# A change to a kernel

A Trainium2 kernel in raw Bass. Each change is traced through the code before it is run; then its result is given, and at the end why.

## The inputs

From the reference program:

~~~python
D_MODEL = 2048
BATCH = 1
SEQ = 256
DEPTH = 1
HEAD_DIM = 128
N_HEADS = 4
BRANCH_WIDTH = N_HEADS * HEAD_DIM
N_BRANCHES = 4
DIFF_DIM = HEAD_DIM // 2
IDX_HEADS = 16
IDX_DIM = 64
TOPK_MAX = 256
DILATED_CONFIGS = ((128, 1), (512, 4), (2048, 16))
N_BUCKETS = 32
MAX_DISTANCE = 2048
BLOCK_Q = 128
RMS_EPS = 1e-6
N_BIAS_HEADS = 3 * N_HEADS
QKV_COLS = 3 * BRANCH_WIDTH
IN_SIZES = (N_BRANCHES * BRANCH_WIDTH, N_BRANCHES * D_MODEL, QKV_COLS, IDX_HEADS * IDX_DIM,
            IDX_DIM, IDX_HEADS, QKV_COLS, N_HEADS, QKV_COLS, QKV_COLS)
IN_OFFSETS = tuple(int(o) for o in np.cumsum(IN_SIZES)[:-1])
N_IN = int(sum(IN_SIZES))
MIX_WIDTH = D_MODEL
GROUP_WIDTH = MIX_WIDTH // 4
N_HEADS_PER_MIXER = GROUP_WIDTH // HEAD_DIM
CHUNK = 128
SHORT_CONV = 3
CONFORMER_CONV = 31
POOL_WINDOWS = (2, 4, 8, 16)
POOL_GROUP = GROUP_WIDTH // len(POOL_WINDOWS)
D_FF = ((8 * D_MODEL // 3 + 255) // 256) * 256
PLE_DIM = 256
EPS = 1e-6
A_COLS = 2 * GROUP_WIDTH
def setup_inputs(seed=0):
    out = dict(first_inputs(seed))
    for name, value in second_inputs(seed + 1).items():
        if name != "x":
            out[name + "_2"] = value
    return out
def setup_inputs(seed=0):
    import zlib
    import numpy as np
    out = dict(_drawn_inputs(seed))
    spreads = {}
    factors = {'diff_lk1': 5.892,
     'diff_lq2': 6.225,
     'diff_subln_w': 3.534,
     'sgu_ln_g_2': 6.134,
     'sgu_ln_b_2': 33.152,
     'sgu_b_2': 4.474,
     'cf_conv_b_2': 5.005,
     'cf_ln_g_2': 3.726,
     'cf_ln_b_2': 8.0,
     'norm_ple_g_2': 34.9,
     'pool_scale_2': 3.158,
     'norm_ffn_g_2': 3.449}
    for name, (base, spread) in spreads.items():
        noise = np.random.default_rng([zlib.crc32(name.encode()), seed]).standard_normal(out[name].shape)
        drawn = base * np.exp(spread * noise) if base else spread * noise
        out[name] = jnp.asarray(drawn.astype(out[name].dtype))
    for name, factor in factors.items():
        out[name] = (out[name] * factor).astype(out[name].dtype)
    return out
~~~

## The kernel

This version passes the check below. Parts that the changes do not touch are left out, as marked.

~~~python
from contextlib import ExitStack
import numpy as np
import concourse.bass as bass
from concourse import mybir
F32 = mybir.dt.float32
F32R = mybir.dt.float32r
I32 = mybir.dt.int32
ACT = mybir.ActivationFunctionType
ALU = mybir.AluOpType
AX = mybir.AxisListType
NEG = -1.0e30
TAKEN = -3.0e38
EPS = 1e-6
R = 5
H = 4
# ... lines 16 to 18 left out
UNIT = 2048
# ... lines 20 to 24 left out
def rows(t, n):
    return bass.AP(t.tensor, t.offset, [[0, 128], [1, n]])
# ... lines 27 to 30 left out
def c4(ap):
    return ap.rearrange("p (c t) -> p c t", c=4)
class Group:
    def __init__(self, number, name, kind, W, cols, parts, first):
        self.number, self.name, self.kind, self.W, self.cols, self.parts = number, name, kind, W, cols, parts
        self.first, self.last = first, first + len(parts) - 1
        self.by_act = name[0] in ("narrow", "qi", "v", "q", "gate", "v2", "scc", "proj", "ple")
        self.freed = 0
K16 = [[(4 * q + k, 4 * q + k) for k in range(4)] for q in range(4)]
MIX_ORDER = (0, 3, 2, 1)
def plan(A):
    groups, units = [], []
# ... lines 43 to 83 left out
    freed = {True: 0, False: 0}
    for g in groups:
        freed[g.by_act] += 1
        g.freed = freed[g.by_act]
    return groups, units
def build_hybrid(nc, A, C, out, scratch):
    with ExitStack() as ctx:
        def sem(name):
            return ctx.enter_context(nc.semaphore(name))
        def sb(name, shape, dt=F32, where=None):
            return (where or ctx).enter_context(nc.sbuf_tensor(name, shape, dt))
        hi = [sb(f"hi{i}", [128, UNIT], F32R) for i in range(H)]
        raw, lo = [], []
# ... lines 97 to 100 left out
        XH = sb("XH", [128, 16, 256], F32R)
        XL = sb("XL", [128, 16, 256], F32R)
# ... lines 103 to 105 left out
        TR = sb("TR", [128, 256])
# ... lines 107 to 111 left out
        def small(n):
            nsm[0] += n
            assert nsm[0] <= 440
            return SM[:, nsm[0] - n:nsm[0]]
        ONE = TR[:, 128:256]
# ... lines 117 to 121 left out
        with ExitStack() as p1:
# ... lines 123 to 129 left out
            QI = sb("QI", [128, 8, 256], F32, p1)
# ... lines 131 to 147 left out
        with ExitStack() as p2:
            MH = sb("MH", [128, 16, 256], F32R, p2)
            ML = sb("ML", [128, 16, 256], F32R, p2)
            X = sb("X", [128, 2, 2048], F32, p2)
            FW = sb("FW", [128, 2048], F32, p2)
        with ExitStack() as p3:
            HP = sb("HP", [128, 4, 288], F32, p3)
            CA = sb("CA", [128, 4, 256], F32, p3)
            CB = sb("CB", [128, 4, 256], F32, p3)
            ST = sb("ST", [128, 3, 256], F32, p3)
            B = sb("B", [128, 4, 1024], F32, p3)
            sb("pad", [128, 1024 * 8 - 1152 - 2048 - 768 - 4096], F32, p3)
            sb("Xagain", [128, 2, 2048], F32, p3)
            B4 = sb("B4", [128, 1088], F32, p3)
            B5 = sb("B5", [128, 1088], F32, p3)
            SW = sb("SW", [128, 4, 128], F32, p3)
# ... lines 164 to 170 stand in the diff
            THF = sb("THF", [128, 1024], F32, p4)
            PP = sb("PP", [128, 2, 256], F32, p4)
            PH = sb("PH", [128, 2, 256], F32R, p4)
            PL = sb("PL", [128, 2, 256], F32R, p4)
            sb("pad4", [128, 8192 - 3072 - 1536], F32, p4)
            sb("Xlast", [128, 2, 2048], F32, p4)
            PJ = sb("PJ", [128, 2, 2048], F32, p4)
        with ExitStack() as p5:
            FG = sb("FG", [128, 2048], F32, p5)
# ... lines 180 to 185 left out
        psA = ctx.enter_context(nc.psum_tensor("psA", [128, 2, 1024], F32))
        psB = ctx.enter_context(nc.psum_tensor("psB", [128, 2, 1024], F32))
        L = [psB[:, 0, 0:384], psB[:, 0, 512:896]]
        PT = psB[:, 1, 0:384]
        OB = psB[:, 1, 512:768]
        JK = psB[:, 0, 0:512]
        quads = [c4(x) for x in (psA[:, 0, :], psA[:, 1, :], psB[:, 0, :], psB[:, 1, :])]
        SPREAD = psB[:, 1, 0:64].rearrange("p (t c) -> p t c", t=2)
        FB, ssp, NW, rx, w0 = small(4), small(4), small(16), small(2), small(2)
        rh, rw, rq, rd, rback = small(2), small(2), small(2), small(2), small(2)
        SUB, lam, pr, s2 = small(1), small(1), small(2), small(2)
        WI, FF, m8 = small(32), small(8), small(16)
# ... lines 198 to 204 stand in the diff
        WI2 = WI.rearrange("p (t c) -> p t c", t=2)
        ls2 = ls.rearrange("p (t c) -> p t c", t=2)
        raw_landed = [sem(f"raw_landed{i}") for i in range(R)]
        hi_made, lo_made, unit_done = sem("hi_made"), sem("lo_made"), sem("unit_done")
        first_landed = [sem(f"first_landed{i}") for i in range(4)]
        first_high, first_low = sem("first_high"), sem("first_low")
        bank_act, bank_dve = sem("bank_act"), sem("bank_dve")
        act_step, dve_step = sem("act_step"), sem("dve_step")
        x_landed = [sem(f"x_landed{i}") for i in range(4)]
        id_landed, vr_landed, rb_landed, oh_landed, fc_landed = [sem(n + "_landed") for n in ("id", "vr", "rb", "oh", "fc")]
        rb_filled, zeros_made, squares_made, rx_made = sem("rb_filled"), sem("zeros_made"), sem("squares_made"), sem("rx_made")
        rd_made, rx_spread, rx_copied, ki_made = sem("rd_made"), sem("rx_spread"), sem("rx_copied"), sem("ki_made")
        nw_turned, nw_made, x_turned, xh_made, xl_made = [sem(n) for n in ("nw_turned", "nw_made", "x_turned", "xh_made", "xl_made")]
        vec_turned, vec_made, sub_made = sem("vec_turned"), sem("vec_made"), sem("sub_made")
        bias_dotted, bias_made, bias_out, bt_landed = [sem(n) for n in ("bias_dotted", "bias_made", "bias_out", "bt_landed")]
        z_tanh = sem("z_tanh")
        spread_done, wi_made, ff_made = sem("spread_done"), sem("wi_made"), sem("ff_made")
        lam_dot, lam_exp = sem("lam_dot"), sem("lam_exp")
        index_dotted, relu_made, index_added = sem("index_dotted"), sem("relu_made"), sem("index_added")
        softlog_made, ls_made, cum_dotted, cq_made = [sem(n) for n in ("softlog_made", "ls_made", "cum_dotted", "cq_made")]
        lsb_made, cum2_dotted, nm_made = sem("lsb_made"), sem("cum2_dotted"), sem("nm_made")
        logits_dotted, logits_read, max_made, exp_made = [sem(n) for n in ("logits_dotted", "logits_read", "max_made", "exp_made")]
        probs_turned, probs_copied, comb_made = sem("probs_turned"), sem("probs_copied"), sem("comb_made")
        values_dotted, heads_read, subsq_made, diff_scaled = [sem(n) for n in ("values_dotted", "heads_read", "subsq_made", "diff_scaled")]
        flip_turned, flip_high, flip_low = sem("flip_turned"), sem("flip_high"), sem("flip_low")
        merged_made, fw_landed = sem("merged_made"), sem("fw_landed")
        xr_landed = [sem(f"xr_landed{i}") for i in range(4)]
        ss1_made, h_made, ss2_made, ss3_made, ss4_made, ss5_made = [sem(n) for n in (
            "ss1_made", "h_made", "ss2_made", "ss3_made", "ss4_made", "ss5_made")]
        srd_made, sb_dotted, sb_made = sem("srd_made"), sem("sb_dotted"), sem("sb_made")
        ln_landed, bs_landed, pw_landed, sw_landed = [sem(n + "_landed") for n in ("ln", "bs", "pw", "sw")]
        sw_turned, sw_made = sem("sw_turned"), sem("sw_made")
        cf_tanh, conv_taps, cm_dotted, cm_made, ca_centered, cv_squared = [sem(n) for n in (
            "cf_tanh", "conv_taps", "cm_dotted", "cm_made", "ca_centered", "cv_squared")]
        var_dotted, ca_normed, cn_tanh, cn_made = [sem(n) for n in ("var_dotted", "ca_normed", "cn_tanh", "cn_made")]
        gelu_sq, gelu_in, gelu_th = sem("gelu_sq"), sem("gelu_in"), sem("gelu_th")
        sgu_mean, sgu_sq, sgu_scale, sgu_norm, sgu_v_made = [sem(n) for n in (
            "sgu_mean", "sgu_sq", "sgu_scale", "sgu_norm", "sgu_v_made")]
        spatial_dotted, sgu_made, pool_ready, pool_dotted = [sem(n) for n in (
            "spatial_dotted", "sgu_made", "pool_ready", "pool_dotted")]
        mix_high, mix_low, short_taps = sem("mix_high"), sem("mix_low"), sem("short_taps")
        ffn_scales, p_landed, p_turned, ph_made, pt_made = [sem(n) for n in (
# ... lines 247 to 253 stand in the diff
        landed, total_landed = [], [0] * R
        for u, (g, _) in enumerate(units):
            total_landed[u % R] += 0 if u == 0 else 32 if g.kind == "narrow" or not isinstance(g.cols, (int, type(None))) else 16
            landed.append(total_landed[u % R])
        def freed(name):
            return named[name].freed
        def done(name):
            return named[name].last + 1
        def bank(g):
            return psA[:, g.number % 2, :]
        MERGED, FIRST, SECOND, HIDDEN, THIRD = 4, 8, 12, 16, 27
# ... lines 265 to 269 left out
        MERGE = {95 + 20 * f: f for f in range(4)}
        TURN1 = {160 + 4 * f: f for f in range(4)}
        TURN2 = {208 + 4 * f: f for f in range(4)}
        TURN3 = {347 + 3 * f: f for f in range(4)}
# ... lines 274 to 279 stand in the diff
            return [(h, c) for h in range(4) for c in range(2)] if b == 2 else [(h, 0) for h in range(4)]
        def turn_of(b, i):
            if b == 2:
                return ((i - 3) // 2, 2) if i in (3, 5, 7, 9) else None
# ... lines 284 to 296 left out
        outv = out[0].rearrange("(t p) n -> p t n", p=128)
        xv = A["x"][0].rearrange("(t p) n -> p t n", p=128)
        def sync_program(e):
            def input_half(c):
                for t in range(2):
                    s = slice(1024 * c, 1024 * c + 1024)
                    e.dma_start(X0[:, t, s], A["x"][0, 128 * t:128 * t + 128, s]).then_inc(x_landed[2 * t + c], 16)
            input_half(0)
# ... lines 305 to 315 stand in the diff
                places = [(g.cols, 512)] if isinstance(g.cols, int) else [(c, 256) for c in g.cols or ()]
                if g.kind == "narrow":
                    places = [(12800, 80), (14416, 4)]
                width = sum(n for _, n in places)
                dst = raw[slot][:, 0:nk * width].rearrange("p (k n) -> p k n", k=nk)
                if u >= R:
                    e.wait_ge(unit_done, u - R + 1)
                at = 0
# ... lines 324 to 334 stand in the diff
                             (VR[72:76, :], vec("cf_ln_b_2")), (VR[76:80, :], vec("pool_scale_2")),
                             (VR[80:81, :], A["diff_subln_w"]),
                             (VR[81:93, :], A["sc_conv_w_2"].rearrange("a j (r c) -> (a j r) c", c=128)),
                             (CR[:, :], A["cf_conv_w_2"].rearrange("a j (r c) -> (a j r) c", c=128)),
# ... lines 339 to 341 left out
            e.dma_start(RB[0:32, :], A["rel_bias"]).then_inc(rb_landed, 16)
            for dst, src in ((OH[0:33, :, :], C["c_oh"]), (CM[:, :], C["c_cm"]), (FB, rows(A["fox_b_f"], 4)),
                             (LQ[:, 0:64], rows(A["diff_lq1"], 64)), (LQ[:, 64:128], rows(A["diff_lk1"], 64)),
# ... lines 345 to 353 left out
            for f in range(4):
                e.dma_start(cols(f), xv[:, :, 512 * f:512 * f + 512]).then_inc(xr_landed[f], 16)
                if f == 0:
                    e.dma_start(FW[:, :], rows(A["final_norm_w"], 2048)).then_inc(fw_landed, 16)
            e.wait_ge(unit_done, done(("out", 3)))
# ... lines 359 to 365 stand in the diff
            e.wait_ge(unit_done, done(("out2", 3)))
            e.dma_start(PP[:, :, :], A["p_2"][0, 0].rearrange("(t p) c -> p t c", p=128)).then_inc(p_landed, 16)
            e.wait_ge(unit_done, done(("down", 11)))
            e.dma_start(FG[:, :], rows(A["final_norm_g_2"], 2048)).then_inc(fg_landed, 16)
        def tensor_program(e):
            def three(dst, A2, B2, first, last):
                e.matmul(dst, A2[0], B2[0], start=first, stop=False, skip_group_check=True)
                e.matmul(dst, A2[0], B2[1], start=False, stop=False, skip_group_check=True)
                return e.matmul(dst, A2[1], B2[0], start=False, stop=last, skip_group_check=True)
# ... lines 375 to 382 left out
            def await_operand(g, i):
# ... lines 384 to 388 left out
                elif name == "branch":
                    e.wait_ge(flip_low, n % 4 + 1)
                elif name == "out":
                    e.wait_ge(flip_low, MERGED + i + 1)
                elif name in ("cf", "v2", "u2", "zd", "scc", "sch", "bg"):
                    e.wait_ge(flip_low, FIRST + i + 1)
                elif name == "out2":
                    e.wait_ge(mix_low, i + 1)
                elif name in ("fg", "fu"):
                    e.wait_ge(flip_low, SECOND + i + 1)
                elif name == "down":
                    e.wait_ge(flip_low, HIDDEN + 4 * (n // 4) + i + 1)
                elif name == "proj":
                    e.wait_ge(pt_made, 1)
                else:
                    e.wait_ge(flip_low, THIRD + i + 1)
            def unit(u):
                g, i = units[u]
                hh, ll, ps = hi[u % H], lo[u % R], bank(g)
                AH, AL = operand(g.name[0])
                part = g.parts[i]
                if u:
                    e.wait_ge(lo_made, u + 1)
                await_operand(g, i)
                if i == 0 and g.number >= 2:
                    before = groups[g.number - 2]
                    e.wait_ge(bank_act if before.by_act else bank_dve, before.freed)
                for j, (_, kb) in enumerate(part):
                    first = i == 0 and j == 0
# ... lines 418 to 420 left out
                    elif u == 0:
                        e.wait_ge(lo_made, 1)
                    if g.kind == "narrow":
                        c = slice(84 * j, 84 * j + 84)
                        x = three(ps[0:84, 0:256], (hh[:, c], ll[:, c]), (AH[:, kb, :], AL[:, kb, :]), first, last)
                    elif g.kind == "N":
                        c = slice(512 * j, 512 * j + 512)
                        for t in range(2):
                            s = slice(128 * t, 128 * t + 128)
                            x = three(ps[:, 512 * t:512 * t + 512], (AH[:, kb, s], AL[:, kb, s]), (hh[:, c], ll[:, c]), first, last)
                    else:
                        for c in range(4):
                            s = slice(512 * j + 128 * c, 512 * j + 128 * c + 128)
# ... lines 434 to 439 stand in the diff
                    for t in range(2):
                        x = e.transpose(ps[:, k, 128 * t:128 * t + 128], src(t, k), ID[:, :])
                x.then_inc(flip_turned, 1)
            def turn_x(half):
# ... lines 444 to 453 left out
            def vectors():
# ... lines 455 to 457 left out
                e.transpose(psB[:, 1, 512:636], CR[:, :], ID[0:124, 0:124]).then_inc(vec_turned, 1)
            def biases():
# ... lines 460 to 463 left out
                e.matmul(psB[0:4, 0, 512:896], RB[:, 8:12], OH[0:33, 1, :], start=True, stop=True).then_inc(bias_dotted, 1)
            def spread():
                e.wait_ge(bank_act, freed(("narrow", 0)))
# ... lines 467 to 470 left out
                e.matmul(psB[64:128, 0, 0:256], ID[0:64, 0:64], KI[0:64, :], start=True, stop=True).then_inc(spread_done, 1)
            def index_head(h):
                o, b, i = 64 * (h % 2), h // 2, h % 2
                if h == 0:
                    e.wait_ge(bank_act, freed(("qi", 1)))
# ... lines 476 to 479 left out
                e.matmul(L[i][:, 256:384], QI[o:o + 64, b, 0:128], KI[o:o + 64, 0:128], start=True, stop=True).then_inc(index_dotted, 1)
# ... lines 481 to 496 left out
            def attend(b, i):
# ... lines 498 to 526 left out
                if i < len(jobs(b)):
# ... lines 528 to 530 left out
                    if i == 0:
                        e.wait_ge(bank_act, freed(("q", b)))
                        e.wait_ge(bank_dve, freed(("k", b)))
                    if i < 2 and b == 0:
                        e.wait_ge(nm_made, 4)
                    elif i < 2:
                        e.wait_ge(flip_low, b)
# ... lines 538 to 548 left out
            def merge(f):
                src = MG[f % 2].rearrange("p (t n) -> p t n", t=2)
                e.wait_ge(merged_made, f + 1)
                e.wait_ge(flip_low, MERGED + f)
                flip(lambda t, k: src[:, t, 128 * k:128 * k + 128], 1)
            def turn_h(n, f):
                e.wait_ge(flip_low, n)
                flip(lambda t, k: X[:, t, 512 * f + 128 * k:512 * f + 128 * k + 128], 1)
            def spatial():
# ... lines 558 to 570 stand in the diff
                    x = e.matmul(dst, ONE, src[:, c, :], start=c == 0, stop=c == 3)
                x.then_inc(counted, 1)
            def side(u):
                if u == 1:
                    turn_x(1)
                if u == 6:
# ... lines 577 to 579 left out
                    e.matmul(psB[:, 0, 0:256], ONE, RD[:, :], start=True, stop=True).then_inc(rx_spread, 1)
# ... lines 581 to 596 left out
                if u == 172:
                    e.wait_ge(srd_made, 1)
                    e.wait_ge(ss2_made, 4)
                    e.matmul(psB[:, 0, 0:256], ONE, ST[:, 0, :], start=True, stop=True).then_inc(sb_dotted, 1)
# ... lines 601 to 613 left out
                if u == 197:
# ... lines 615 to 617 left out
                    e.wait_ge(sgu_made, 1)
# ... lines 619 to 624 left out
                if u in TURN2:
                    e.wait_ge(bank_dve, freed(("out2", TURN2[u])))
# ... lines 627 to 635 left out
                if u in TURNH:
                    j = TURNH[u]
                    e.wait_ge(bank_dve, freed(("fu", j)))
                    e.wait_ge(flip_low, HIDDEN + j)
                    flip(lambda t, k: HB[:, t, 128 * k:128 * k + 128], 1)
                if u in TURN3:
                    e.wait_ge(bank_dve, freed(("down", 8 + TURN3[u])))
                    turn_h(THIRD + TURN3[u], TURN3[u])
            e.wait_ge(zeros_made, 1)
            for _ in range(WARM):
                e.matmul(psA[:, 0, 0:256], QI[:, 0, 0:128], QI[:, 0, :], start=True, stop=True)
# ... lines 647 to 657 stand in the diff
                steps[0] += 1
                x.then_inc(act_step, 1)
                e.wait_ge(act_step, steps[0])
            def split(u):
                g, i = units[u]
                m = 672 if g.kind == "narrow" else 512 * len(g.parts[i])
                e.wait_ge(raw_landed[u % R], landed[u])
                if u >= H:
                    e.wait_ge(unit_done, u - H + 1)
                e.activation(hi[u % H][:, 0:m], raw[u % R][:, 0:m], ACT.Copy).then_inc(hi_made, 1)
            def first_split():
                for k in range(4):
                    s = slice(512 * k, 512 * k + 512)
                    e.wait_ge(first_landed[k], 16)
                    e.activation(hi[0][:, s], raw[0][:, s], ACT.Copy).then_inc(first_high if k < 3 else hi_made, 1)
            def high(n, dst, pair, scale):
                ps = c4(psB[:, pair, :])
                e.wait_ge(flip_turned, n + 1)
                if isinstance(scale, float):
                    e.activation(dst, ps, ACT.Copy, scale=scale).then_inc(flip_high, 1)
# ... lines 678 to 681 left out
            def squares(f, src, dst, made):
                fs = slice(512 * f, 512 * f + 512)
                if f:
                    e.wait_ge(made, f)
                finish(e.activation(JK, src[:, 0, fs], ACT.Square, accum_out=dst[:, f:f + 1]))
                e.activation(JK, src[:, 1, fs], ACT.Square, accum_out=dst[:, 4 + f:5 + f]).then_inc(made, 1)
            def input_squares(half):
                for t in range(2):
                    n = 2 * half + t
                    e.wait_ge(x_landed[2 * t + half], 16)
                    if n:
                        e.wait_ge(squares_made, n)
                    e.activation(flat(YN[:, :, :]), X0[:, t, 1024 * half:1024 * half + 1024], ACT.Square,
                                 accum_out=ssp[:, 2 * t + half:2 * t + half + 1]).then_inc(squares_made, 1)
            def turn_x(f):
# ... lines 697 to 704 stand in the diff
                    hs = slice(128 * h, 128 * h + 128)
                    e.wait_ge(values_dotted, HEAD0[b] + h + 1)
                    if h == 0:
                        e.wait_ge(flip_turned, 2)
                    for t in range(2):
                        ob = OB[:, 128 * t:128 * t + 128]
                        e.activation(YN[:, t, hs], ob, ACT.Copy)
                        if h or t:
                            e.wait_ge(subsq_made, 2 * h + t)
                        e.activation(JQ, ob, ACT.Square, accum_out=ssd[:, 4 * t + h:4 * t + h + 1]).then_inc(subsq_made, 1)
                turn = turn_of(b, i)
                if turn:
# ... lines 717 to 721 left out
                    e.activation(PS[:, h % 2, :], PT, ACT.Copy).then_inc(probs_copied, 1)
                if i < len(jobs(b)):
# ... lines 724 to 739 left out
                    for a, s in HALVES:
                        m = 2 * i + a
                        e.wait_ge(max_made, 2 * job + a + 1)
                        e.activation(PB[:, at, s], LB[:, k, s], ACT.Exp, bias=nm[:, m:m + 1],
                                     accum_out=sm[:, m:m + 1]).then_inc(exp_made, 1)
# ... lines 745 to 870 left out
            def post(g):
# ... lines 872 to 899 left out
                elif name == "gate":
                    e.wait_ge(unit_done, g.last + 1)
                    e.wait_ge(flip_low, 3 if n == 0 else 4)
                    if n >= 2:
                        e.wait_ge(bank_dve, freed(("branch", n - 2)))
                    e.activation(THG[n % 2][:, 0:512], ps[:, 0:512], ACT.Tanh, scale=rh[:, 0:1])
                    e.activation(THG[n % 2][:, 512:1024], ps[:, 512:1024], ACT.Tanh, scale=rh[:, 1:2]).then_inc(bank_act, 1)
                elif name == "out":
                    e.wait_ge(bank_dve, g.freed)
# ... lines 909 to 913 left out
                elif name == "v2":
                    e.wait_ge(unit_done, g.last + 1)
                    e.wait_ge(srd_made, 1)
                    e.activation(B[:, 0, 0:512], ps[:, 0:512], ACT.Copy, scale=sr[:, 0:1])
                    e.activation(B[:, 0, 512:1024], ps[:, 512:1024], ACT.Copy, scale=sr[:, 1:2]).then_inc(bank_act, 1)
# ... lines 919 to 921 left out
                elif name == "bg":
                    e.wait_ge(bank_dve, g.freed)
                    part_high(c4(B[:, 3, :]), 1, 1.0)
                elif name == "out2":
                    e.wait_ge(bank_dve, g.freed)
                    squares(n, X, ss3, ss3_made)
                elif name == "fg":
                    e.wait_ge(unit_done, g.last + 1)
                    e.wait_ge(ffn_scales, 1)
                    if n:
                        e.wait_ge(bank_dve, freed(("fg", n - 1)))
                    e.activation(THF[:, 0:512], ps[:, 0:512], ACT.Tanh, scale=hr2[:, 0:1])
                    e.activation(THF[:, 512:1024], ps[:, 512:1024], ACT.Tanh, scale=hr2[:, 1:2]).then_inc(fg_tanh, 1)
                elif name == "down" and n >= 8:
                    e.wait_ge(bank_dve, g.freed)
                    squares(n - 8, X, ss4, ss4_made)
# ... lines 938 to 944 stand in the diff
                    if n:
                        e.wait_ge(ple_sum, 2 * n)
                    e.activation(THF[:, 0:512], ps[:, 0:512], ACT.Tanh, scale=hr3[:, 0:1]).then_inc(ple_tanh, 1)
                    e.activation(THF[:, 512:1024], ps[:, 512:1024], ACT.Tanh, scale=hr3[:, 1:2]).then_inc(bank_act, 1)
                    e.wait_ge(ple_sum, 2 * n + 1)
                    if n:
                        e.wait_ge(ss5_made, n)
                    finish(e.activation(JK, X[:, 0, fs], ACT.Square, accum_out=ss5[:, n:n + 1]))
                    e.wait_ge(ple_sum, 2 * n + 2)
                    e.activation(JK, X[:, 1, fs], ACT.Square, accum_out=ss5[:, 4 + n:5 + n]).then_inc(ss5_made, 1)
# ... lines 955 to 957 left out
            e.activation(NW, psB[:, 1, 1008:1024], ACT.Copy).then_inc(nw_made, 1)
# ... lines 959 to 963 left out
            for u in range(n_units):
                side(u)
                if 0 < u < n_units - AHEAD:
                    split(u + AHEAD)
# ... lines 968 to 996 stand in the diff
                finish(e.tensor_reduce(dst, src.rearrange("p (t f) -> p t f", t=2), AX.X, ALU.add))
            def split(u):
                g, i = units[u]
                m = 672 if g.kind == "narrow" else 512 * len(g.parts[i])
                e.wait_ge(hi_made, u + 1)
                e.tensor_tensor(lo[u % R][:, 0:m], raw[u % R][:, 0:m], hi[u % H][:, 0:m].bitcast(F32),
                                ALU.subtract).then_inc(lo_made, 1)
            def low(n, dst, dstH, pair, scale):
                ps, dH = c4(psB[:, pair, :]), dstH.bitcast(F32)
                e.wait_ge(flip_high, n + 1)
                if isinstance(scale, float):
                    e.scalar_tensor_tensor(out=dst, in0=ps, scalar=scale, in1=dH, op0=ALU.mult,
                                           op1=ALU.subtract).then_inc(flip_low, 1)
                else:
# ... lines 1011 to 1013 left out
                    x.then_inc(flip_low, 1)
# ... lines 1015 to 1029 left out
            def first_split():
                for k in range(4):
                    s = slice(512 * k, 512 * k + 512)
                    if k < 3:
                        e.wait_ge(first_high, k + 1)
                    else:
                        e.wait_ge(hi_made, 1)
# ... lines 1037 to 1045 stand in the diff
            def lambda_dots():
                q4 = LQ.rearrange("p (c x d) -> p c x d", c=2, x=2)
                w = LB[:, 0, 0:128].rearrange("p (c d) -> p c d", c=2)
                e.wait_ge(oh_landed, 7 * 16)
                e.wait_ge(bias_dotted, 1)
                finish(e.tensor_tensor(w, q4[:, :, 0, :], q4[:, :, 1, :], ALU.mult))
                e.tensor_reduce(s2, w, AX.X, ALU.add).then_inc(lam_dot, 1)
                e.wait_ge(lam_exp, 1)
                finish(e.scalar_tensor_tensor(out=lam, in0=pr[:, 1:2], scalar=-0.2, in1=pr[:, 0:1],
                                              op0=ALU.add, op1=ALU.subtract))
# ... lines 1056 to 1072 left out
            def forget_head(h):
# ... lines 1074 to 1077 left out
                e.tensor_scalar(lsb[:, 128:256], ONE, ls2[:, 1, h:h + 1], None, ALU.mult).then_inc(lsb_made, 1)
# ... lines 1079 to 1082 left out
                e.scalar_tensor_tensor(out=NM[:, h, 256:384], in0=L[i][:, 0:128], scalar=cq[:, h:h + 1],
                                       in1=rev(CM[:, :], 127, 128), op0=ALU.subtract, op1=ALU.subtract).then_inc(nm_made, 1)
# ... lines 1085 to 1214 left out
            def side(u):
                z2 = B[:, 0, :].rearrange("p (t n) -> p t n", t=2)
# ... lines 1217 to 1373 left out
            def post(g):
                name, n = g.name
                ps = bank(g)
                if name == "z":
                    z = Z2[:, n % 2, :, :].rearrange("p t n -> p (t n)")
                    e.wait_ge(z_tanh, n + 1)
                    e.scalar_tensor_tensor(out=z, in0=z, scalar=1.0, in1=ps, op0=ALU.add, op1=ALU.mult).then_inc(bank_dve, 1)
                elif name == "k":
                    if n:
                        e.wait_ge(logits_dotted, JOB0[n])
                    e.wait_ge(unit_done, g.last + 1)
                    e.wait_ge(rx_copied, 1)
                    e.tensor_tensor(KT[:, :, :], c4(ps), over(RX[:, :], 4), ALU.mult).then_inc(bank_dve, 1)
                elif name == "branch":
                    f, b = n // 4, n % 4
                    m = MG[f % 2]
                    e.wait_ge(unit_done, g.last + 1)
                    e.wait_ge(bank_act, freed(("gate", n)))
                    e.wait_ge(flip_turned, 3 if n == 0 else 4 if f < 2 else MERGED + f - 1)
                    e.scalar_tensor_tensor(out=TM[:, :] if b else m, in0=THG[n % 2], scalar=1.0, in1=ps, op0=ALU.add,
                                           op1=ALU.mult).then_inc(bank_dve, 1)
                    e.wait_ge(bank_dve, g.freed)
                    if b == 3:
                        e.tensor_tensor(m, m, TM[:, :], ALU.add).then_inc(merged_made, 1)
                    elif b:
                        finish(e.tensor_tensor(m, m, TM[:, :], ALU.add))
                elif name == "out":
                    e.wait_ge(unit_done, g.last + 1)
                    e.wait_ge(xr_landed[n], 16)
                    e.tensor_tensor(cols(n), cols(n), ps.rearrange("p (t n) -> p t n", t=2), ALU.add).then_inc(bank_dve, 1)
# ... lines 1404 to 1406 left out
                elif name == "cf":
                    cs = slice(2 * n, 2 * n + 2)
                    e.wait_ge(unit_done, g.last + 1)
                    e.wait_ge(sb_made, 1)
                    e.tensor_tensor(CA[:, cs, :], c4(ps)[:, 0:2, :], over(SB[:, :], 2), ALU.mult)
                    e.tensor_tensor(CB[:, cs, :], c4(ps)[:, 2:4, :], over(SB[:, :], 2), ALU.mult).then_inc(bank_dve, 1)
                elif name == "u2":
                    e.wait_ge(unit_done, g.last + 1)
                    e.tensor_tensor(c4(B[:, 3, :]), c4(ps), over(SB[:, :], 4), ALU.mult).then_inc(bank_dve, 1)
                elif name == "zd":
                    e.memset(PA[:, :, 0:16], 0.0)
                    e.wait_ge(unit_done, g.last + 1)
# ... lines 1419 to 1426 stand in the diff
                    e.wait_ge(bank_act, freed(("scc", 0)))
                    e.tensor_tensor(SCt[:, :, 2:258], c4(ps), c4(B[:, 0, :]), ALU.mult).then_inc(bank_dve, 1)
                elif name == "bg":
                    t = c4(B[:, 3, :])
                    e.wait_ge(unit_done, g.last + 1)
                    e.tensor_tensor(t, c4(ps), c4(B[:, 2, :]), ALU.mult).then_inc(bank_dve, 1)
                    part_low(t, 1, 1.0, 4)
                elif name == "out2":
                    e.wait_ge(unit_done, g.last + 1)
# ... lines 1436 to 1439 left out
                    x.then_inc(bank_dve, 1)
                elif name == "fg":
                    e.wait_ge(fg_tanh, n + 1)
                    e.scalar_tensor_tensor(out=GA[:, :], in0=THF[:, :], scalar=1.0, in1=ps, op0=ALU.add,
                                           op1=ALU.mult).then_inc(bank_dve, 1)
                elif name == "fu":
                    e.wait_ge(unit_done, g.last + 1)
                    e.wait_ge(bank_dve, freed(("fg", n)))
# ... lines 1448 to 1451 left out
                                                   in1=GA[:, 512 * t:512 * t + 512], op0=ALU.mult, op1=ALU.mult)
                    x.then_inc(bank_dve, 1)
                elif name == "down":
                    f = n % 4
# ... lines 1456 to 1462 stand in the diff
                        if t:
                            e.wait_ge(bank_act, g.freed)
                        else:
                            e.wait_ge(ple_tanh, n + 1)
                        finish(e.scalar_tensor_tensor(out=th, in0=th, scalar=1.0, in1=PJ[:, t, fs], op0=ALU.add, op1=ALU.mult))
                        e.scalar_tensor_tensor(out=X[:, t, fs], in0=th, scalar=0.5, in1=X[:, t, fs], op0=ALU.mult,
                                               op1=ALU.add).then_inc(ple_sum, 1)
                    e.wait_ge(ple_sum, 2 * n + 2)
                    e.wait_ge(fg_landed, 16)
                    finish(e.tensor_tensor(PJ[:, :, fs], cols(n), over(FG[:, fs], 2), ALU.mult))
            e.memset(RB[:, :], 1.0).then_inc(rb_filled, 1)
            e.memset(QI[:, 0:4, :], 0.0).then_inc(zeros_made, 1)
# ... lines 1475 to 1478 left out
            for u in range(n_units):
                side(u)
                if 0 < u < n_units - AHEAD:
                    split(u + AHEAD)
# ... lines 1483 to 1494 stand in the diff
                sync_program(e)
            @block.scalar
            def _(e):
                scalar_program(e)
            @block.vector
            def _(e):
                vector_program(e)
            @block.tensor
            def _(e):
                tensor_program(e)
            @block.gpsimd
            def _(e):
# ... lines 1507 to 1556 left out
~~~

## The check

Each version is built for the chip and then run in the instruction-level simulator with its race detector on. The run must end, and the outputs must be finite and agree with the reference within bounds. A version can fail by a data race, a semaphore race, a deadlock, NaN or inf, wrong values, a read of memory that it has not written, or a refusal by the build. The simulator fills memory that was never written with NaN and refuses most reads of bytes that still belong to an earlier tile.

## Change 1, to the kernel above

~~~diff
--- before.py
+++ after.py
@@ -164,7 +164,7 @@
             PW = sb("PW", [128, 4, 128], F32, p3)
             LG = sb("LG", [128, 2, 512], F32, p3)
             SB = sb("SB", [128, 256], F32, p3)
-            BS = sb("BS", [1, 512], F32, p3)
+            BS = sb("BS", [128, 512], F32, p3)
         with ExitStack() as p4:
             GA = sb("GA", [128, 1024], F32, p4)
             HB = sb("HB", [128, 2, 512], F32, p4)
@@ -198,7 +198,7 @@
         ex, ls, cq = small(8), small(8), small(8)
         nm, sm, ri = small(16), small(16), small(16)
         ssd, rsd, wd = small(8), small(8), small(8)
-        ss1, ss2, ss3, ss4, ss5 = small(8), small(8), small(8), small(8), small(8)
+        ss1, ss2, ss3, ss4, ss5 = small(8), small(8), small(8), small(8), small(9)
         r1, sr, v2, w2_, rr_, hr2, r2h, hr3, r5 = [small(2) for _ in range(9)]
         gm, gv, gy, gw = small(8), small(8), small(8), small(8)
         FC = small(64)
@@ -247,7 +247,8 @@
             "ffn_scales", "p_landed", "p_turned", "ph_made", "pt_made")]
         fg_tanh, ple_scale, ple_tanh, ple_sum, fg_landed = [sem(n) for n in (
             "fg_tanh", "ple_scale", "ple_tanh", "ple_sum", "fg_landed")]
-        r5_made, scaled_act, scaled_dve, out_stored = [sem(n) for n in ("r5_made", "scaled_act", "scaled_dve", "out_stored")]
+        half_done, r5_made, scaled_act, scaled_dve, out_stored = [sem(n) for n in (
+            "half_done", "r5_made", "scaled_act", "scaled_dve", "out_stored")]
         groups, units = plan(A)
         n_units = len(units)
         named = {g.name: g for g in groups}
@@ -274,6 +275,7 @@
         TURNH = {named[("fu", j)].last + 2: j for j in range(11)}
         TAPS = [(j, c) for j in range(31) for c in range(2)]
         CONV = {177 + 9 * h + i: (h, TAPS[2 + CHUNK * i if i else 0:2 + CHUNK * i + CHUNK]) for h in range(2) for i in range(9)}
+        LAST = ((0, 0, 512), (1, 0, 256), (1, 256, 256))
         KINDS = ("dsa", "fox", "diff", "dil")
         JOB0, HEAD0 = (0, 4, 8, 16), (0, 4, 8, 12)
         def jobs(b):
@@ -305,11 +307,10 @@
             w = A["w_in"][0].rearrange("(k p) n -> p k n", p=128)
             for k in range(4):
                 e.dma_start(raw[0][:, 512 * k:512 * k + 512], w[:, k, 11776:12288]).then_inc(first_landed[k], 16)
+            input_half(1)
             for u, (g, i) in enumerate(units):
                 if u == 0:
                     continue
-                if u == 2:
-                    input_half(1)
                 slot, part = u % R, g.parts[i]
                 k0, nk = part[0][0], len(part)
                 w = g.W.rearrange("(k p) n -> p k n", p=128)[:, k0:k0 + nk, :]
@@ -324,11 +325,14 @@
                 for c, n in places:
                     e.dma_start(dst[:, :, at:at + n], w[:, :, c:c + n]).then_inc(raw_landed[slot], 16)
                     at += n
-            for n, (t, c) in enumerate(((0, 1024), (1, 0), (1, 1024))):
-                e.wait_ge(scaled_dve, n + 1)
-                e.dma_start(outv[:, t, c:c + 1024], PJ[:, t, c:c + 1024]).then_inc(out_stored, 16)
-            e.wait_ge(out_stored, 64)
+            for t in range(2):
+                for f in (3, 2):
+                    fs = slice(512 * f, 512 * f + 512)
+                    e.wait_ge(scaled_dve, 2 * t + 4 - f)
+                    e.dma_start(outv[:, t, fs], PJ[:, t, fs]).then_inc(out_stored, 16)
+            e.wait_ge(out_stored, 8 * 16)
         def gpsimd_program(e):
+            e.wait_ge(unit_done, 1)
             for dst, src in ((VR[0:16, :], vec("norm_w")), (VR[16:32, :], vec("norm_mix_g_2")),
                              (VR[32:48, :], vec("norm_ffn_g_2")), (VR[48:64, :], vec("norm_ple_g_2")),
                              (VR[64:68, :], vec("cf_conv_b_2")), (VR[68:72, :], vec("cf_ln_g_2")),
@@ -359,7 +363,7 @@
             e.wait_ge(srd_made, 1)
             e.dma_start(LG[:, 0, :], rows(A["sgu_ln_g_2"], 512)).then_inc(ln_landed, 16)
             e.dma_start(LG[:, 1, :], rows(A["sgu_ln_b_2"], 512)).then_inc(ln_landed, 16)
-            e.dma_start(BS[:, :], A["sgu_b_2"].rearrange("a h t -> a (h t)")).then_inc(bs_landed, 16)
+            e.dma_start(BS[:, :], rows(A["sgu_b_2"], 512)).then_inc(bs_landed, 16)
             e.dma_start(PW[:, :, :], A["pool_w_2"][0].rearrange("g c d -> c g d")).then_inc(pw_landed, 16)
             e.dma_start(B[:, 1, 0:512].rearrange("p (h s) -> p h s", h=4),
                         A["sgu_w_2"][0].rearrange("h t s -> t h s")).then_inc(sw_landed, 16)
@@ -434,6 +438,26 @@
                             x = three(ps[:, 256 * c:256 * c + 256], (hh[:, s], ll[:, s]), (AH[:, kb, :], AL[:, kb, :]),
                                       first and c % 2 == 0, last)
                 x.then_inc(unit_done, 1)
+            def last_group():
+                g = groups[-1]
+                ps, before = bank(g), groups[-3]
+                e.wait_ge(bank_act if before.by_act else bank_dve, before.freed)
+                def part(i, t, c0, n):
+                    u, s = g.first + i, slice(128 * t, 128 * t + 128)
+                    hh, ll = hi[u % H], lo[u % R]
+                    e.wait_ge(lo_made, u + 1)
+                    e.wait_ge(flip_low, THIRD + i + 1)
+                    for j, (_, kb) in enumerate(g.parts[i]):
+                        c = slice(512 * j + c0, 512 * j + c0 + n)
+                        x = three(ps[:, 512 * t + c0:512 * t + c0 + n], (XH[:, kb, s], XL[:, kb, s]), (hh[:, c], ll[:, c]),
+                                  i == 0 and j == 0, i == 3 and j == 3)
+                    return x
+                part(0, 0, 0, 512)
+                part(0, 1, 0, 512)
+                for t, c0, n in ((0, 0, 512), (1, 0, 256), (1, 256, 256)):
+                    for i in range(1, 4):
+                        x = part(i, t, c0, n)
+                    x.then_inc(half_done, 1)
             def flip(src, pair):
                 ps = c4(psB[:, pair, :])
                 for k in range(4):
@@ -558,13 +582,11 @@
                 ps, z2 = c4(psB[:, 1, :]), B[:, 0, :].rearrange("p (t n) -> p t n", t=2)
                 e.wait_ge(sgu_v_made, 1)
                 e.wait_ge(sw_made, 1)
-                e.wait_ge(bs_landed, 16)
                 e.wait_ge(flip_low, FIRST + 4)
                 for h in range(4):
                     for t in range(2):
                         o = ps[:, h, 128 * t:128 * t + 128]
-                        e.matmul(o, z2[:, t, 128 * h:128 * h + 128], SW[:, h, :], start=True, stop=False)
-                        x = e.matmul(o, ONE[0:1, :], BS[0:1, 128 * h:128 * h + 128], start=False, stop=True)
+                        x = e.matmul(o, z2[:, t, 128 * h:128 * h + 128], SW[:, h, :], start=True, stop=True)
                 x.then_inc(spatial_dotted, 1)
             def channel_sum(dst, src, counted):
                 for c in range(4):
@@ -647,11 +669,14 @@
             e.wait_ge(id_landed, 32)
             e.transpose(psB[:, 1, 1008:1024], VN[:, :], ID[0:16, 0:16]).then_inc(nw_turned, 1)
             turn_x(0)
-            for u in range(n_units):
+            for _ in range(4):
+                e.matmul(psB[:, 0, 0:256], QI[:, 0, 0:128], QI[:, 0, :], start=True, stop=True)
+            for u in range(n_units - 4):
                 side(u)
                 unit(u)
                 if u == 193:
                     spatial()
+            last_group()
         def scalar_program(e):
             steps = [0]
             def finish(x):
@@ -697,8 +722,7 @@
                 e.wait_ge(x_turned, f + 1)
                 for k in range(4):
                     c = 4 * f + k
-                    x = e.activation(XH[:, c, :], quads[f][:, k, :], ACT.Copy, scale=NW[:, c:c + 1])
-                x.then_inc(xh_made, 1)
+                    e.activation(XH[:, c, :], quads[f][:, k, :], ACT.Copy, scale=NW[:, c:c + 1]).then_inc(xh_made, 1)
             def attend(b, i):
                 h = value_of(b, i)
                 if h is not None and b == 2:
@@ -938,7 +962,7 @@
                 elif name == "proj":
                     e.wait_ge(unit_done, g.last + 1)
                     e.activation(PJ[:, :, 512 * n:512 * n + 512], ps.rearrange("p (t n) -> p t n", t=2), ACT.Copy).then_inc(bank_act, 1)
-                elif name == "ple":
+                elif name == "ple" and n < 3:
                     fs = slice(512 * n, 512 * n + 512)
                     e.wait_ge(unit_done, g.last + 1)
                     e.wait_ge(ple_scale, 1)
@@ -968,29 +992,52 @@
                 g, i = units[u]
                 if u == g.last:
                     post(g)
-            e.wait_ge(r5_made, 1)
-            e.activation(PJ[:, 0, 0:1024], PJ[:, 0, 0:1024], ACT.Copy, scale=r5[:, 0:1]).then_inc(scaled_act, 1)
-            e.wait_ge(scaled_act, 1)
-            e.dma_start(outv[:, 0, 0:1024], PJ[:, 0, 0:1024]).then_inc(out_stored, 16)
+            ps = bank(groups[-1])
+            e.wait_ge(ple_sum, 6)
+            for m, (t, c, n) in enumerate(LAST):
+                ts = slice(512 * t + c, 512 * t + c + n)
+                e.wait_ge(half_done, m + 1)
+                e.activation(THF[:, ts], ps[:, ts], ACT.Tanh, scale=hr3[:, t:t + 1]).then_inc(ple_tanh, 1)
+                e.wait_ge(ple_sum, 7 + m)
+                e.wait_ge(ss5_made, 3 + m)
+                e.activation(JK[:, 0:n], X[:, t, 1536 + c:1536 + c + n], ACT.Square,
+                             accum_out=ss5[:, 3 + 4 * t + c // 256:4 + 4 * t + c // 256]).then_inc(ss5_made, 1)
+                if m == 1:
+                    continue
+                e.wait_ge(r5_made, t + 1)
+                for f in range(2):
+                    fs = slice(512 * f, 512 * f + 512)
+                    e.activation(PJ[:, t, fs], PJ[:, t, fs], ACT.Copy, scale=r5[:, t:t + 1]).then_inc(scaled_act, 1)
+                for f in range(2):
+                    fs = slice(512 * f, 512 * f + 512)
+                    e.wait_ge(scaled_act, 2 * t + f + 1)
+                    e.dma_start(outv[:, t, fs], PJ[:, t, fs]).then_inc(out_stored, 16)
         def vector_program(e):
             steps = [0]
             def finish(x):
                 steps[0] += 1
                 x.then_inc(dve_step, 1)
                 e.wait_ge(dve_step, steps[0])
-            def rsqrt(v, y, w, made=None):
+            def rsqrt(v, y, w):
                 yi = y.bitcast(I32)
                 finish(e.tensor_scalar(yi, v.bitcast(I32), 1, None, ALU.logical_shift_right))
                 finish(e.tensor_scalar(yi, yi, -1.0, float(0x5F3759DF), ALU.mult, ALU.add))
-                for n in range(3):
+                for _ in range(3):
                     finish(e.tensor_tensor(w, y, y, ALU.mult))
                     finish(e.scalar_tensor_tensor(out=w, in0=w, scalar=-0.5, in1=v, op0=ALU.mult, op1=ALU.mult))
-                    x = e.scalar_tensor_tensor(out=y, in0=w, scalar=1.5, in1=y, op0=ALU.add, op1=ALU.mult)
-                    if made and n == 2:
-                        x.then_inc(made, 1)
-                        e.wait_ge(made, 1)
-                    else:
+                    finish(e.scalar_tensor_tensor(out=y, in0=w, scalar=1.5, in1=y, op0=ALU.add, op1=ALU.mult))
+            def rsqrt_column(v, y, w, value):
+                yi = y.bitcast(I32)
+                finish(e.tensor_scalar(v, v, 0.5 / 2048, 0.5 * EPS, ALU.mult, ALU.add))
+                finish(e.tensor_scalar(yi, v.bitcast(I32), 1, None, ALU.logical_shift_right))
+                finish(e.tensor_scalar(yi, yi, -1.0, float(0x5F3759DF - (1 << 22) - (1 << 31)), ALU.mult, ALU.add))
+                for n in range(3):
+                    finish(e.scalar_tensor_tensor(out=w, in0=y, scalar=y, in1=v, op0=ALU.mult, op1=ALU.mult))
+                    x = e.scalar_tensor_tensor(out=y, in0=w, scalar=1.5, in1=y, op0=ALU.subtract, op1=ALU.mult)
+                    if n < 2:
                         finish(x)
+                x.then_inc(r5_made, 1)
+                e.wait_ge(r5_made, value)
             def mean_eps(v, n):
                 finish(e.tensor_scalar(v, v, 1.0 / n, EPS, ALU.mult, ALU.add))
             def row_sums(src, dst):
@@ -1037,9 +1084,9 @@
                     e.tensor_tensor(lo[0][:, s], raw[0][:, s], hi[0][:, s].bitcast(F32),
                                     ALU.subtract).then_inc(first_low if k < 3 else lo_made, 1)
             def turn_x(f):
-                e.wait_ge(xh_made, f + 1)
                 for k in range(4):
                     c = 4 * f + k
+                    e.wait_ge(xh_made, 4 * f + 2 * (k // 2) + 2)
                     x = e.scalar_tensor_tensor(out=XL[:, c, :], in0=quads[f][:, k, :], scalar=NW[:, c:c + 1],
                                                in1=XH[:, c, :].bitcast(F32), op0=ALU.mult, op1=ALU.subtract)
                 x.then_inc(xl_made, 1)
@@ -1419,8 +1466,12 @@
                     e.tensor_tensor(PA[:, :, 16:272], c4(ps), over(SB[:, :], 4), ALU.mult).then_inc(bank_dve, 1)
                 elif name == "scc":
                     gelu_end(B[:, 3, :], B[:, 2, :], 2)
+                    ps, t4 = [x.rearrange("p (h t s) -> p h t s", h=4, t=2) for x in (psB[:, 1, :], B[:, 2, :])]
                     e.wait_ge(spatial_dotted, 1)
-                    e.tensor_tensor(B[:, 3, :], B[:, 3, :], psB[:, 1, :], ALU.mult).then_inc(sgu_made, 1)
+                    e.wait_ge(bs_landed, 16)
+                    e.tensor_tensor(t4[:, :, 0, :], ps[:, :, 0, :], c4(BS[:, :]), ALU.add)
+                    finish(e.tensor_tensor(t4[:, :, 1, :], ps[:, :, 1, :], c4(BS[:, :]), ALU.add))
+                    e.tensor_tensor(B[:, 3, :], B[:, 3, :], B[:, 2, :], ALU.mult).then_inc(sgu_made, 1)
                 elif name == "sch":
                     e.memset(SCt[:, :, 0:2], 0.0)
                     e.wait_ge(unit_done, g.last + 1)
@@ -1456,7 +1507,7 @@
                     e.wait_ge(unit_done, g.last + 1)
                     e.wait_ge(bank_dve, g.freed - 1)
                     e.tensor_tensor(cols(f), cols(f), ps.rearrange("p (t n) -> p t n", t=2), ALU.add).then_inc(bank_dve, 1)
-                elif name == "ple":
+                elif name == "ple" and n < 3:
                     fs = slice(512 * n, 512 * n + 512)
                     for t in range(2):
                         th = THF[:, 512 * t:512 * t + 512]
@@ -1483,12 +1534,22 @@
                 g, i = units[u]
                 if u == g.last:
                     post(g)
-            e.wait_ge(ss5_made, 4)
-            row_sums(ss5, v2)
-            mean_eps(v2, 2048)
-            rsqrt(v2, r5, w2_, r5_made)
-            for n, (t, c) in enumerate(((0, 1024), (1, 0), (1, 1024))):
-                e.tensor_scalar(PJ[:, t, c:c + 1024], PJ[:, t, c:c + 1024], r5[:, t:t + 1], None, ALU.mult).then_inc(scaled_dve, 1)
+            fs = slice(1536, 2048)
+            for m, (t, c, n) in enumerate(LAST):
+                th, v = THF[:, 512 * t + c:512 * t + c + n], v2[:, t:t + 1]
+                xs = slice(1536 + c, 1536 + c + n)
+                e.wait_ge(ple_tanh, 4 + m)
+                finish(e.scalar_tensor_tensor(out=th, in0=th, scalar=1.0, in1=PJ[:, t, xs], op0=ALU.add, op1=ALU.mult))
+                e.scalar_tensor_tensor(out=X[:, t, xs], in0=th, scalar=0.5, in1=X[:, t, xs], op0=ALU.mult,
+                                       op1=ALU.add).then_inc(ple_sum, 1)
+                if m == 1:
+                    continue
+                e.wait_ge(ss5_made, 4 + m)
+                finish(e.tensor_reduce(v, ss5[:, 4 * t:4 * t + 4 + t], AX.X, ALU.add))
+                rsqrt_column(v, r5[:, t:t + 1], w2_[:, t:t + 1], t + 1)
+                e.scalar_tensor_tensor(out=PJ[:, t, fs], in0=X[:, t, fs], scalar=r5[:, t:t + 1], in1=FG[:, fs], op0=ALU.mult,
+                                       op1=ALU.mult).then_inc(scaled_dve, 1)
+                e.tensor_scalar(PJ[:, t, 1024:1536], PJ[:, t, 1024:1536], r5[:, t:t + 1], None, ALU.mult).then_inc(scaled_dve, 1)
         with nc.Block() as block:
             @block.sync
             def _(e):
~~~

### Trace

1. The hunks in order.
   - BS goes from [1,512] to [128,512]. ss5 goes from 8 to 9 columns. Semaphore half_done and tuple LAST are new.
   - Sync: `input_half(1)` moves earlier, and there are four output stores with `out_stored` 128.
   - gpsimd: a leading `wait_ge(unit_done, 1)`, and BS is loaded broadcast.
   - PE: new `last_group`. `spatial` loses its bias matmuls and its bs_landed wait. Four warm matmuls go to psB[:,0,0:256]. The loop stops at n_units-4.
   - ACT: xh_made increments per k; "ple" is limited to n<3; the tail is new.
   - DVE: `rsqrt` loses `made`, `rsqrt_column` is new, turn_x waits change, scc adds the bias, "ple" is limited to n<3, and the tail is new.

2. Space. The [1,512] BS already reserved its bytes on every partition, so nothing moves. The printed `small` calls sum to 350 before and 351 after, against 440. Any calls in the omitted lines cannot be counted, but growth is one column.

3. Spatial bias. The removed matmul added BS[h,s] to every partition of `ps[:, h, 128*t...]`. The new code views psB[:,1,:] as (h t s) and adds c4(BS), indexed (h, s), for t=0 and t=1: the same value. The output goes to B[:,2,:], the scratch of `gelu_end`, whose body is left out. Each add has one PSUM input. The second add is finished before the product reads B2, and VectorE is a strict FIFO. The lost PE wait on bs_landed reappears as `e.wait_ge(bs_landed, 16)` before the adds.

4. The gpsimd wait. Could unit 0 need a gpsimd load? PE needs `id_landed` 32 first. Its two DMAs are not in the printed gpsimd lines. Three omitted ACT lines stand right before the NW copy, where they would fit, but the issuer is not visible. No cycle appears in the printed lines.

5. turn_x. For f=0, ACT gives xh_made 1,2,3,4. DVE waits 2 for k=0,1 and 4 for k=2,3. Each k is 256 fp32, so k=0,1 fill one 2 KiB bank and k=2,3 the next. DVE starts on a bank only when ACT has read both its pieces. For f=3 the waits are 14 and 16, the last being the total.

6. Warm matmuls. They read QI[:,0,:], covered by the earlier `wait_ge(zeros_made, 1)`. They write psB[:,0], which the printed code next uses through PE itself. No conflict is visible there.

7. Missing unit_done increments. `last_group` adds none, so the count ends at n_units-4. Sync's last wait is (n-1)-5+1 = n-5. ACT's last split waits (n-1)-4+1 = n-4, just reached. Both post branches skip the last group. TURN3's last key, 356, serves the third flips that the first ple group already needs, so it precedes the skipped last four sides.

8. Operands in `last_group`. Units n-4..n-1 occupy all four hi slots and four of five lo slots, and no later split overwrites them. part(0,0,0,512) and part(0,1,0,512) start the two banks once each. Parts 1 to 3 accumulate over (0,0,512), (1,0,256) and (1,256,256), so every column receives all 16 kb. Partial sums are right.

9. Counts in the tail. After n=0,1,2: ple_sum 6, ple_tanh 3, ss5_made 3. For m=0,1,2 ACT brings ple_tanh to 4,5,6, and DVE waits 4+m. DVE brings ple_sum to 7,8,9, and ACT waits 7+m. ss5_made reaches 4,5,6, and DVE waits 4 and 6. The squares land in ss5 columns 3, 7, 8. The reductions take 0:4 and 4:9. Column 8 is written before its read.

10. Is `rsqrt_column` right? v becomes half the mean plus half EPS. Halving lowers the bits by 2^23, or 2^22 after the shift, and the constant subtracts 2^22. The -2^31 sets the sign, giving about -y0 within int32 range. `(w - 1.5) * y` flips the sign each pass: negative, positive, negative, positive after three. The result is positive with the right magnitude.

11. Output. DVE scales columns 1536:2048, then 1024:1536. Sync waits 1,2 and 3,4 for f=3,2. ACT scales 0:1024 in two pieces, with scaled_act waits 1,2,3,4. Eight DMAs of 16 give 128, matching the final wait.

12. Banks in the tail. The group area psA[:, k, :] is 1024 fp32, two banks: columns 0:512 for t=0 and 512:1024 for t=1. At m=0 ACT reads 0:512 after half_done 1 while PE writes 512:1024, a different bank. That closes.

13. At m=1, PE increments half_done to 2 on the last matmul of (1,0,256) and goes straight on to (1,256,256), writing `ps[:, 768:1024]`. There is no wait on ACT between them; the only waits in `part` are lo_made and flip_low, both already met. ACT waits `half_done` 2 and issues `e.activation(THF[:, ts], ps[:, ts], ACT.Tanh, ...)` with ts = 512:768. Columns 512:768 and 768:1024 share one 2 KiB bank on all four quadrants. Does any line order the read against those writes? half_done 3 comes after all of them, and ACT does not wait for it at m=1. ple_sum and ss5_made do not reach PE. None does.

14. Is sharing a bank at disjoint columns harmless? The Trainium skill's PSUM page says a TensorE write and a ScalarE read in one bank and quadrant collide even at disjoint columns, with an error and wrong reads, and that PSUM must be guarded by bank. Time leaves room for it: (1,256,256) is 3 units x 4 blocks x 3 = 36 matmuls of 256 columns, about 4 µs even at the warm rate, starting exactly when ACT is released. ACT's m=0 work can finish during the equally long preceding piece.

15. Weighing. Counts, arithmetic, slot lifetimes and stores close in the printed lines. The unordered ScalarE read of 512:768 against TensorE writes of 768:1024 in the same bank stays open on every schedule. The forecast is a PSUM bank conflict in the last group; the remaining doubt is whether the detector applies the rule by bank rather than by byte.

Verdict before the run: it fails with a data race (chance of passing: 30 in 100).

### Result

The version failed with a data race.

~~~text
PsumBankConflict: PSUM bank conflict (core 0): Activation READ(psA) and the earlier PE WRITE(psA) both use PSUM bank 1, partitions 0-31, and nothing orders them: the earlier instruction is PE instruction #11006 and engine Activation is only synchronized with PE instructions through #10970.
Prior Instruction I-17169 :  PE Matmult out=[dt.float32@psA_set+768:[[2048, 128], [1, 256]]] in=[dt.float32r@hi1_set+1792:[[2048, 128], [1, 256]], dt.float32r@XL_set+3968:[[4096, 128], [1, 128]]] start_tensor_calc=False stop_tensor_calc=True tile_size=(128, 128) tile_position=(0, 0)  update:S[half_done]++1
Current Instruction I-2687 : ACT Activation wait:S[half_done]>=2 out=[dt.float32@THF_set+512:[[1024, 128], [1, 256]]] in=[dt.float32@psA_set+512:[[2048, 128], [1, 256]], 0, dt.float32@SM_set+252:[[440, 128], [1, 1]], 0] func=ActivationFunctionType.Tanh  update:S[ple_tanh]++1
~~~

## Trying a fix

Step 13 found this: PE #11006 writes psA+768 while Activation, released by half_done 2 (through #10970), reads psA+512, both bank 1. PE must wait for that Tanh, ple_tanh 5, before piece (1,256,256); delaying ACT would abolish the split. Piece (0,0,512) has its own bank.

~~~diff
--- before.py
+++ after.py
@@ -456,4 +456,6 @@
                 part(0, 1, 0, 512)
                 for t, c0, n in ((0, 0, 512), (1, 0, 256), (1, 256, 256)):
+                    if c0:
+                        e.wait_ge(ple_tanh, 5)
                     for i in range(1, 4):
                         x = part(i, t, c0, n)
~~~

ple_tanh is 3 after the earlier groups, 4 at m=0 and 5 when the Tanh over 512:768 completes, so the last writes follow that read. That Tanh needs only half_done 2 and the m=0 exchange with DVE, neither of which needs the third piece, so no cycle forms. The has_written bits survive the read. A later fault in the tail that the conflict hid is the remaining risk; its counts and column ranges close. Chance of passing: 88 in 100.

The patched version passed the check.

The run confirms that the wait for `ple_tanh` 5 orders the last writes after the Tanh's read; the patched version was not run on a chip. The patch cures the fault. It gives up the overlap of piece (1, 256, 256) with that Tanh and ACT's work at m = 0, the wait for `r5_made` included. "abolish the split" is too wide: delaying ACT at m = 1 would leave the split between t = 0 and t = 1.

## Why change 1 failed

The deciding rule, from the message and the Trainium skill's PSUM page, is order by bank and quadrant, not by column. Before the change the ple post waited `unit_done` for the whole group before its Tanh, so no matmul of that group was left to write.

A chip would be harmed whenever the accesses overlap. That can happen: 36 matmuls into the bank follow the increment that ACT waits for, and ACT reads the bank once its work at m = 0 is done.

The trace in hindsight. The forecast was right, and by the real cause. Steps 13 and 14 decided it, and both hold. The result settles step 15's doubt: the detector applies the rule by bank. Step 4 rested on left-out lines for who issues the identity load, and step 3 left the body of `gelu_end` unseen. The patched version keeps those edits and passed, which supports them in the simulator, though no run tested any of them alone. The trace named no second fault, and the patched run showed none.

To carry over. When a semaphore is moved earlier so that another engine may read part of a PSUM accumulation, check that every matmul issued after that increment, until the read is done, writes other banks or other quadrants; disjoint columns of one bank are not enough.
